# A change to a kernel

A Trainium2 kernel in raw Bass. Each change is traced through the code before it is run; then its result is given, and at the end why.

## The inputs

From the reference program:

~~~python
D_MODEL = 1024
BATCH = 1
SEQ = 256
DEPTH = 2
D_MIX = D_MODEL
D_FF = 2816
NSA_HEADS = 8
NSA_KV_GROUPS = 2
NSA_HEAD_DIM = 64
NSA_GROUP_SIZE = NSA_HEADS // NSA_KV_GROUPS
NSA_OUT = NSA_HEADS * NSA_HEAD_DIM
NSA_KV_DIM = NSA_KV_GROUPS * NSA_HEAD_DIM
CMP_BLOCK = 32
CMP_STRIDE = 16
SLC_BLOCK = 64
SLC_TOPK = 8
WINDOW = 512
Q_BLOCK = 128
POOL_WINDOWS = (2, 4, 8, 16)
POOL_GROUPS = 4
POOL_GROUP_DIM = 64
POOL_DIM = POOL_GROUPS * POOL_GROUP_DIM
GLA_HEADS = 4
GLA_KEY_DIM = 32
GLA_VAL_DIM = 64
GLA_GATE_RANK = 16
GLA_TAU = 16.0
GLA_CHUNK = 64
GLA_QK = GLA_HEADS * GLA_KEY_DIM
GLA_OUT = GLA_HEADS * GLA_VAL_DIM
IN_SPLITS = (NSA_OUT, NSA_KV_DIM, NSA_KV_DIM, NSA_KV_DIM, NSA_KV_DIM, NSA_KV_DIM, NSA_KV_DIM,
             3 * NSA_HEADS, POOL_DIM, GLA_QK, GLA_QK, GLA_OUT, GLA_GATE_RANK, GLA_OUT)
D_IN = NSA_OUT + 6 * NSA_KV_DIM + 3 * NSA_HEADS + POOL_DIM + 2 * GLA_QK + 2 * GLA_OUT + GLA_GATE_RANK
ALPHA = (2.0 * DEPTH) ** 0.25
LN_EPS = 1e-5
def setup_inputs(seed=0):
    out = dict(first_inputs(seed))
    for name, value in second_inputs(seed + 1).items():
        if name != "x":
            out[name + "_2"] = value
    return out
def setup_inputs(seed=0):
    import zlib
    import numpy as np
    out = dict(_drawn_inputs(seed))
    spreads = {}
    factors = {'cmp_pe': 3.684,
     'gla_ba': 3.363,
     'gla_norm_g': 3.501,
     'ada_b_2': 2.834,
     'ln_mix_b_2': 3.331,
     'ln_ffn_g_2': 8.388,
     'ln_ffn_b_2': 9.415,
     'mlstm_conv_b_2': 4.379,
     'mlstm_norm_w_2': 35.122,
     'mlstm_skip_2': 42.294,
     's5_lambda_re_2': 64.0,
     's5_lambda_im_2': 54.36,
     's5_b_re_2': 47.824,
     's5_b_im_2': 63.448,
     's5_c_re_2': 63.232,
     's5_c_im_2': 49.792,
     's5_log_dt_2': 40.752,
     's5_b_glu_2': 23.86,
     'ln_mix_g_2': 3.007}
    for name, (base, spread) in spreads.items():
        noise = np.random.default_rng([zlib.crc32(name.encode()), seed]).standard_normal(out[name].shape)
        drawn = base * np.exp(spread * noise) if base else spread * noise
        out[name] = __import__('jax').numpy.asarray(drawn.astype(out[name].dtype))
    for name, factor in factors.items():
        out[name] = (out[name] * factor).astype(out[name].dtype)
    return out
~~~

## The kernel

This version passes the check below. Parts that the changes do not touch are left out, as marked.

~~~python
from contextlib import ExitStack
import numpy as np
import concourse.bass as bass
from concourse import mybir
F32 = mybir.dt.float32
F32R = mybir.dt.float32r
U32 = mybir.dt.uint32
ALU = mybir.AluOpType
ACT = mybir.ActivationFunctionType
AX_X = mybir.AxisListType.X
P = 128
SEQ = 256
NT = SEQ // P
D = 1024
KD = D // P
DEPTH = 2
D_FF = 2816
CHUNK = 512
# ... lines 19 to 26 left out
HEADS, HD, GROUPS = 8, 64, 2
REP = HEADS // GROUPS
# ... lines 29 to 31 left out
GLA_H, GLA_K, GLA_V, GLA_CHUNK, GLA_TAU = 4, 32, 64, 64, 16.0
# ... lines 33 to 36 left out
IN_PANELS = [(1560, 512), (2072, 272), (0, 512), (512, 384), (896, 408), (1304, 256)]
# ... lines 38 to 49 left out
SLOTS = 4
SLOT = KD * CHUNK
# ... lines 52 to 84 left out
    at, cols, start = {}, [], 0
    for name, a in parts.items():
        a = np.asarray(a, np.float32)
        at[name] = (start, a.shape[1])
# ... lines 89 to 93 left out
        self.sem, self.value = sem, 0
# ... lines 95 to 99 left out
class Events:
    def __init__(self, sem, names):
        self.sem, self.names = sem, list(names)
        self.at = {n: i + 1 for i, n in enumerate(self.names)}
        assert len(self.at) == len(self.names)
        self.made = 0
    def inc(self, name, rep=0):
        assert self.at[name] + rep * len(self.names) == self.made + 1, (name, self.names[self.made % len(self.names)])
        self.made += 1
        return self.sem, 1
    def after(self, name, rep=0):
        return self.sem, rep * len(self.names) + self.at[name]
class Panel:
    def __init__(self, slot, landed, over, before):
        self.slot, self.landed, self.over, self.before = slot, landed, over, before
class Ring:
    def __init__(self, freed):
        self.freed, self.uses, self.landed = freed, [0] * (SLOTS + 1), [[0, 0] for _ in range(SLOTS + 1)]
        self.over, self.next = [[None, None] for _ in range(SLOTS + 1)], 0
    def take(self, slot=None, dmas=1, over=None):
        if slot is None:
            slot = self.next
            self.next = (slot + 1) % SLOTS
        self.landed[slot][0] += 16 * dmas
        if over is None:
            self.uses[slot] += 1
            over = self.freed[slot], self.uses[slot]
        before, self.over[slot] = self.over[slot], [over, over]
        return Panel(slot, self.landed[slot][0], over, [b for i, b in enumerate(before) if b is not None and b not in before[:i]])
    def take_place(self, place, over):
        slot, at = divmod(place, 2)
        self.landed[slot][at] += 16
        before, self.over[slot][at] = self.over[slot][at], over
# ... lines 133 to 135 left out
        self.place, self.landed, self.before = place, landed, before
TAIL = SLOTS
# ... lines 138 to 145 left out
HALF = SLOT // 2
UPPERS = 3
# ... lines 148 to 153 left out
def program(nc, A, out, const_at, stages, ctx):
    def sb(name, shape, dt=F32):
        return ctx.enter_context(nc.sbuf_tensor(name, shape, dt))
    def sem(name):
        return ctx.enter_context(nc.semaphore(name))
    psum = ctx.enter_context(nc.psum_tensor("psum", [P, 8, 512], F32))
# ... lines 160 to 173 left out
    cols_b = sb("cols_b", [P, 110])
# ... lines 175 to 185 left out
    over = sb("over", [1, 1], mybir.dt.int32)
# ... lines 187 to 193 left out
    with ExitStack() as named:
        ring, tail, xT, z, arena = (named.enter_context(nc.sbuf_tensor(n, shape, F32)) for n, shape in places)
    ring_r, tail_r, xT_r, z_r, arena_r = (sb(n + "_r", shape, F32R) for n, shape in places)
    class Carve:
        def __init__(self, start=0, end=ARENA, of=None):
            self.at, self.end, self.of = start, end, arena if of is None else of
        def take(self, *dims, parts=P):
            n = int(np.prod(dims))
            v = self.of[0:parts, self.at:self.at + n]
            self.at += n
            assert self.at <= self.end, (self.at, self.end)
            if len(dims) == 1:
                return v
            names = "abcd"[:len(dims)]
            return v.rearrange(f"p ({' '.join(names)}) -> p {' '.join(names)}", **dict(zip(names[1:], dims[1:])))
    cv = Carve()
# ... lines 210 to 226 left out
    acc_done = sem("acc_done")
# ... lines 228 to 250 left out
    mixP = Events(sem("mix_pe"), ["gv", "gr", "ga", "gqk", "pre", "q0", "q1", "kdT", "at", "kskw", "dS", "kcvc", "vs", "vwgl",
                                  "gla0", "gla1", "s0", "s1", "cmp1", "t0", "t1", "v0", "s2", "v1", "s3", "cmp2", "sc",
                                  "t2", "u", "s4", "v2", "pool1", "t3", "pool2", "v3", "s5", "pcT", "oC", "t4", "oc0",
                                  "v4", "t5", "oc1", "wo0"])
    mixA = Events(sem("mix_act"), ["ga", "abs", "ex", "ln1", "eb", "enb", "ekd", "sr", "q0", "q1", "kdT", "kskw", "vs", "vw",
                                   "gates", "sq0", "sq1", "ss_std", "e0", "e1", "pT0", "pT1", "g1", "e2", "e3", "pT2",
                                   "pc_exp", "u", "pool1", "pT3", "e4", "pool2", "pcT", "oC", "oT0", "pT4", "e5", "pT5",
                                   "oT1"])
    mixV = Events(sem("mix_dve"), ["gqk", "gl_v", "gl_b", "gl_dd", "gv", "gl_kd", "at", "s_blk", "zc", "ss", "m0", "m1", "oC0",
                                   "oC1", "p0", "p1", "pT0", "pT1", "m2", "g1rep", "m3", "kcT", "vblk", "p2", "pc_bias",
                                   "pc_sub", "pT2", "p3", "pc", "m4", "pT3", "p4", "m5", "pT4", "p5", "pT5"])
# ... lines 262 to 267 stand in the diff
    mlP = Events(sem("ml_pe"), [f"in{j}" for j in range(9)] + ["reps"] + [f"in{j}" for j in range(9, 16)] +
                 ["gates", "v0", "v1", "gsel"] + [f"v{j}" for j in range(2, 8)] + ["F"] + [f"q{j}" for j in six] +
                 ["abc", "q6", "q7", "S0", "S1", "T0", "T1"] + [f"n{j}" for j in eight] + [f"h{i}" for i in turned] +
                 ["wo0", "wo1", "wo2"])
    mlA = Events(sem("ml_act"), ["up0", "up1", "xh0", "xh1"] + [n for j in eight for n in (f"up{j + 2}", f"in{j}")] +
# ... lines 273 to 275 left out
    mlV = Events(sem("ml_dve"), ["lo0", "xl0", "xl1", "lo1", "bd_v", "spread"] +
# ... lines 277 to 281 left out
    mlG = Events(sem("ml_pool"), ["zeros"] + [f"y{i}" for i in turned])
# ... lines 283 to 311 left out
    def s5_dve_order():
# ... lines 313 to 321 left out
        return names + ["xl0", f"y{KD - 2}", "low0", f"y{KD - 1}", "xl1", "low1", "bias_low"] + [f"low{i}" for i in range(2, 8)]
    s5P = Events(sem("s5_pe"), [f"bt{i}" for i in range(4)] + s5_pe_order() +
                 ["gate00", "gate01", "val00", "val01", "gate10", "val10", "gate11", "val11"])
    s5A = Events(sem("s5_act"), ["dt", "mag", "abs", "cos", "mag2"] + [f"bt{i}" for i in range(4)] + s5_act_order() +
                 ["ones", "bias", "up0", "up1", "up2", "gelu1", "xh1", "up3", "sig00", "sig01"] +
                 [f"up{i}" for i in range(4, 8)] + ["sig10", "sig11"])
    s5V = Events(sem("s5_dve"), ["lam_dt", "turn", "b_wide", "b_next"] + s5_dve_order())
    s5G = Events(sem("s5_pool"), ["ct_clear"] + [n for k in range(KD) for n in (f"x{2 * k}", f"x{2 * k + 1}", f"c{k}")])
    rg = Ring(ring_freed)
    PN = {}
    def plan_ffn(key):
        base = FFN_HALVES * (5 if key == "moe" else key)
        for i in range(FFN_HALVES):
            PN[key, i] = rg.take_place(PLACE_OF[i], (halves_used, base + i + 1))
        PN[key, "upper"] = [rg.take(slot, dmas=0, over=(halves_used, base + FFN_HALVES)) for slot in (3, TAIL)]
        rg.next = 2
    STRIDE = {}
    for st in stages:
        if st.startswith("ffn"):
# ... lines 341 to 347 stand in the diff
                PN["mix", l, "in", i] = rg.take(i % 3, dmas=HEADS if i == Q_PANEL else 1, over=mixP.after(PANEL_END[i], l))
            PN["mix", l, "out", 0] = rg.take(1, dmas=GROUPS + 1, over=mixP.after("wo0", l))
            PN["mix", l, "out", 1] = rg.take(2, dmas=GROUPS + 1, over=(acc_done, 1 + l))
        elif st == "mlstm":
            for i in range(8):
                PN["ml", "in", i] = rg.take(i % 3, over=mlP.after(f"in{2 * i + 1}"))
            PN["ml", "upper"] = [rg.take(slot, dmas=0, over=mlP.after("in15")) for slot in (3, TAIL)]
            rg.next = 0
            for name, slot, last_use in (("bd", 0, "q7"), ("s", 2, "h00")):
                PN["ml", "scratch_" + name] = rg.take(slot, dmas=0, over=mlP.after(last_use))
            for i, slot in enumerate((3, 0, 1, 2)):
                PN["ml", "out", i] = rg.take(slot, over=mlP.after(f"wo{i}") if i < 3 else (acc_done, 3))
        elif st == "s5":
            for name in "sx":
                PN["s5", "scratch_" + name] = rg.take(dmas=0, over=s5P.after("y7") if name == "x" else s5G.after(f"x{S5_UNITS - 1}"))
            for i in range(4):
                PN["s5", "glu", i] = rg.take(i, over=s5P.after(("gate01", "val01", "gate11", "val11")[i]))
        elif st == "moe":
            MOE_BEFORE = [list(o) for o in rg.over]
            before = [list(n) for n in rg.landed]
            plan_ffn("moe")
            STRIDE["landed"] = [[b - a for a, b in zip(was, now)] for was, now in zip(before, rg.landed)]
            for i in range(PLACES):
                sem_, n = rg.over[i // 2][i % 2]
                PN["moe", i].before = sem_, n - FFN_HALVES
    def slot_of(pn):
        return tail if pn.slot == TAIL else ring[:, pn.slot, :]
    def landed(pn):
        return ring_landed[pn.slot], pn.landed
    def landed_half(pn, e=None):
        slot, at = divmod(pn.place, 2)
        n = pn.landed if e is None else e * STRIDE["landed"][slot][at] + pn.landed
        return (ring_landed, half_landed)[at][slot], n
    def place(pn, of=None):
        slot, at = divmod(pn.place, 2)
        return (ring if of is None else of)[:, slot, at * HALF:(at + 1) * HALF]
    def panel(pn, k, w, first=0):
        return slot_of(pn)[:, first:first + k * w].rearrange("p (k w) -> p k w", w=w)
    def load_panel(sp, pn, pieces):
        for freed, n in pn.before:
            sp.wait_ge(freed, n)
        for dst, src in pieces:
            sp.dma_start(dst, src).then_inc(ring_landed[pn.slot], 16)
    def load_half(sp, pn, src, e=None):
        if pn.before is not None:
            freed, n = pn.before
            sp.wait_ge(freed, n if e is None else e * FFN_HALVES + n)
# ... lines 395 to 449 left out
    def columns_act(act):
        act.wait_ge(param_cols, 4)
        act.copy(cols_a[:, :], psum[:, 0, 0:120]).then_inc(param_ready, 1)
        act.copy(cols_b[:, :], psum[:, 1, 0:110]).then_inc(param_ready, 1)
        act.copy(lam[:, :], psum[:, 2, 0:96]).then_inc(param_ready, 1)
        act.copy(pe_col[:, :, :], psum[:, 3, 0:4 * CMP_BLOCK].rearrange("p (v j) -> p v j", v=4)).then_inc(param_ready, 1)
        act.wait_ge(param_ready, 4)
        act.activation(cond[:, :], cols_b[:, 96:104], ACT.Silu).then_inc(param_ready, 1)
# ... lines 458 to 493 left out
    def copy_xT_act(act, q, t):
        for b in range(2):
# ... lines 496 to 499 left out
            act.copy(dst, psum[:, i, :].rearrange("p (k n) -> p k n", k=4)).then_inc(xT_ready, 1)
# ... lines 501 to 518 left out
    def split_xT_dve(dve, q, t):
        for b in range(2):
# ... lines 521 to 523 left out
            dve.tensor_tensor(xT_r[:, part[0], part[1]], psum[:, i, :].rearrange("p (k n) -> p k n", k=4),
                              xh[:, t, part[0], :], ALU.subtract).then_inc(xl_ready, 1)
    def split_u_act(act, n, t):
        act.wait_ge(xT_ready, 4 * (7 if n == 0 else 9) + 2 * (t + 1))
        act.copy(xh[:, t, :, :], xT[:, :, t * P:(t + 1) * P]).then_inc(xh_ready, 1)
    def split_u_dve(dve, n, t):
        part = slice(t * P, (t + 1) * P)
        dve.wait_ge(xh_ready, NT * n + t + 1)
        dve.tensor_tensor(xT_r[:, :, part], xT[:, :, part], xh[:, t, :, :], ALU.subtract).then_inc(xl_ready, 2)
# ... lines 533 to 613 left out
    cv = Carve(of=arena_r)
    hT = cv.take(FT, SEQ)
    hTl = cv.take(FT, SEQ)
    cv = Carve(cv.at)
# ... lines 618 to 622 left out
    cv = Carve(ada_w_end - 2 * HALF)
# ... lines 624 to 630 left out
    xh = z_r[:, :, :].rearrange("p t (k n) -> p t k n", k=KD)
    upper = [ring_r[:, 3, 0:HALF], ring_r[:, 3, HALF:], tail_r[:, :]]
    cv = Carve(of=arena_r)
# ... lines 634 to 637 left out
    cv = Carve(cv.at)
    pick = cv.take(NT, P)
    spread = cv.take(NT, P)
    cv = Carve(cv.at, of=arena_r)
# ... lines 642 to 645 left out
    class Pass:
# ... lines 647 to 666 left out
        def before(self, g, lag=2):
# ... lines 668 to 690 left out
    def ffn_pe(pe, r):
# ... lines 692 to 697 left out
        def half_up(i):
            kind, c, j = half_of(i)
            low = place(PN[key, i], ring_r)
# ... lines 701 to 705 left out
            low = low.rearrange("p (k n) -> p k n", n=w)
# ... lines 707 to 761 left out
        def last_halves():
            q = [q for q in FFN_OF if FFN_OF[q] == r.n][0]
            last = range(FFN_HALVES - UPPERS, FFN_HALVES)
            for t in range(tiles):
                for i in last:
# ... lines 767 to 770 left out
                    low = place(PN[key, i], ring_r).rearrange("p (f n) -> p f n", n=D)
# ... lines 772 to 782 left out
        def half_down(i):
            f0 = half_of(i)[1]
            low = place(PN[key, i], ring_r)
            pe.wait_ge(lower_ready, r.halves + (i + 1))
            up_ = upper[i % UPPERS].rearrange("p (f n) -> p f n", n=D)
            low = low.rearrange("p (f n) -> p f n", n=D)
# ... lines 789 to 864 left out
    def upper_act(act, r, i):
        act.wait_ge(*landed_half(PN[r.key, i], r.e))
        before = PN[r.key, "upper"][i // 2].before if r.e is None and i < UPPERS else []
# ... lines 868 to 872 left out
        act.copy(upper[i % UPPERS], place(PN[r.key, i])).then_inc(upper_ready, 1)
    def lower_dve(dve, r, i):
        raw, low = place(PN[r.key, i]), place(PN[r.key, i], ring_r)
        dve.wait_ge(upper_ready, r.halves + (i + 1))
        dve.tensor_tensor(low, raw, upper[i % UPPERS], ALU.subtract).then_inc(lower_ready, 1)
# ... lines 878 to 920 left out
    def ffn_dve(dve, step, r):
# ... lines 922 to 934 left out
        def lower_h(c):
            nf = CHUNKS[c][1] // P
            for t in range(tiles):
                part = slice(4 * c, 4 * c + nf), slice(t * P, (t + 1) * P)
                dve.wait_ge(hT_ready, r.first + (tiles * c + t + 1))
                dve.tensor_tensor(r.hTl[:, part[0], part[1]],
                                  r.banks(c, t)[0][:, 0:nf * P].rearrange("p (f n) -> p f n", f=nf),
                                  r.hT[:, part[0], part[1]], ALU.subtract).then_inc(hL_ready, 1)
# ... lines 943 to 979 left out
    def ada(dve, step, n, c, j):
# ... lines 981 to 986 left out
        sums = ada_acc[:, j * (CHUNK // 2):(j + 1) * (CHUNK // 2)]
# ... lines 988 to 998 left out
    def mod_out(dve, n, c, sums):
# ... lines 1000 to 1008 left out
        else:
            bias = cols_b[:, l * 48 + a * 4:l * 48 + a * 4 + 4]
            dve.scalar_tensor_tensor(mod_col[:, l, v, part * 4:part * 4 + 4], sums[:, 0:4],
                                     1.0 if v in (1, 4) else 0.0, bias, ALU.add, ALU.add).then_inc(mod_ready, 1)
    def load_ada(pool, i):
        l, a = divmod(i, 12)
        for j in range(2):
            if i > 0:
                pool.wait_ge(ada_ready, 2 * i - 1 + j)
            c0 = a * CHUNK + j * (CHUNK // 2)
            pool.dma_start(ada_w[:, j, :, :], rows(A["ada_w_2"][l])[:, :, c0:c0 + CHUNK // 2]).then_inc(ada_landed[j], 16)
    def gate_pool(pool, n):
        for c in range(NC):
# ... lines 1022 to 1028 left out
            if v in (2, 5):
                j = 2 * (2 * l + v // 3) + part
                pool.wait_ge(mod_ready, i + 1)
                pool.dma_start(gate_dram[j // 2:j // 2 + 1, part * CHUNK:(part + 1) * CHUNK],
                               gate_row[0:1, j % 2, :]).then_inc(gate_stored, 16)
    cv = Carve()
    qT = cv.take(REP, SEQ)
    kT = cv.take(2, SEQ)
    vv = cv.take(2, NT, P)
    gates = cv.take(NT, 3 * HEADS)
    zc = cv.take(2, 2, SEQ)
    g1 = cv.take(2, CMP_STRIDE)
    g1rep = cv.take(HEADS, CMP_STRIDE)
# ... lines 1042 to 1047 stand in the diff
    sr = cv.take(NT, GLA_H * GLA_V)
    gl_min, gl_abs, gl_b, gl_eb, gl_enb, gl_ekd = (cv.take(SEQ) for _ in range(6))
    gl_q, gl_k, gl_kd = (cv.take(SEQ) for _ in range(3))
    kdT = cv.take(NT, P)
    s_blk = cv.take(4, GLA_H * GLA_V)
# ... lines 1053 to 1056 left out
    oC = cv.take(NT, GLA_H * GLA_V)
    pooledT = cv.take(2, SEQ)
    pieces_at = cv.at
    pT = cv.take(2, 2 * CHUNK)
    p_sb = cv.take(2, 2 * CHUNK)
    pc = cv.take(NT, HEADS, CMP_STRIDE)
    pc_max = cv.take(NT * HEADS)
    pc_sum = cv.take(NT * HEADS)
    pcT = cv.take(NT, P)
    nmax = cv.take(6, HEADS)
    rsum = cv.take(6, HEADS)
    o_w = cv.take(6, HEADS)
# ... lines 1069 to 1075 stand in the diff
        at, views = 0, []
        for i, first, w in PIECES[c]:
            views.append(mix_upper[c % 3][:, at:at + KD * w].rearrange("p (k w) -> p k w", w=w))
            at += KD * w
        return views
    def raw_pieces(l, c, of=None):
        views = []
        for i, first, w in PIECES[c]:
            slot = (ring if of is None else of)[:, PN["mix", l, "in", i].slot, 0:KD * IN_PANELS[i][1]]
            views.append(slot.rearrange("p (k w) -> p k w", w=IN_PANELS[i][1])[:, :, first:first + w])
        return views
    def mix_high_act(act, l, c):
        for i, first, w in PIECES[c]:
            act.wait_ge(*landed(PN["mix", l, "in", i]))
        if c < 2:
            act.wait_ge(mod_done, (2 * l + 1) * NC)
        elif c == 2:
            for b in PN["mix", l, "upper"].before:
# ... lines 1094 to 1096 left out
        for high, raw in zip(upper_pieces(c), raw_pieces(l, c)):
            ins = act.copy(high, raw)
        ins.then_inc(*mixH.inc(f"hi{c}", l))
    def mix_low_dve(dve, l, c):
        dve.wait_ge(*mixH.after(f"hi{c}", l))
        for high, raw, low in zip(upper_pieces(c), raw_pieces(l, c), raw_pieces(l, c, ring_r)):
            ins = dve.tensor_tensor(low, raw, high, ALU.subtract)
        ins.then_inc(*mixL.inc(f"lo{c}", l))
    def mix_split_x_dve(dve, q, t):
        for b in range(2):
            i = 2 * t + b
            part = slice(4 * b, 4 * b + 4), slice(t * P, (t + 1) * P)
# ... lines 1109 to 1114 stand in the diff
        w = rows(A["w_in"][l])
        for i, (c0, n) in enumerate(IN_PANELS):
            if i == 3:
                pn = PN["mix", l, "w1"]
# ... lines 1119 to 1121 left out
            pn = PN["mix", l, "in", i]
            if i == Q_PANEL:
                dst = panel(pn, KD, n).rearrange("p k (r g d) -> p k r g d", r=REP, g=GROUPS)
                src = w[:, :, 0:n].rearrange("p k (g r d) -> p k g r d", g=GROUPS, r=REP)
                load_panel(sp, pn, [(dst[:, :, r, g, :], src[:, :, g, r, :]) for r in range(REP) for g in range(GROUPS)])
            else:
                load_panel(sp, pn, [(panel(pn, KD, n), w[:, :, c0:c0 + n])])
        for i in range(2):
            pn = PN["mix", l, "out", i]
            cols = slice(i * CHUNK, (i + 1) * CHUNK)
            attended = A["w_out"][l][0:NSA, cols].rearrange("(g r d) n -> g d r n", g=GROUPS, r=REP)
            dst = panel(pn, KD, CHUNK)
            load_panel(sp, pn, [(dst[g * HD:(g + 1) * HD, 0:REP, :], attended[g]) for g in range(GROUPS)] +
                       [(dst[:, REP:KD, :], rows(A["w_out"][l])[:, REP:KD, cols])])
# ... lines 1136 to 1140 left out
    def mix_acc(t):
        first = 0 if t == 0 else 6
        return psum[:, first:first + 2, :].rearrange("p b n -> p (b n)")
    def mix_pe(pe, l, q):
        def features(dst, c, j, first, m):
            pe.wait_ge(*mixL.after(f"lo{c}", l))
            high, low = upper_pieces(c)[j], raw_pieces(l, c, ring_r)[j]
            cols = slice(first, first + m)
            by_tile = dst.rearrange("p (t n) -> p t n", t=NT)
            for k in range(KD):
                pe.matmul(by_tile, high[:, k, cols], xh[:, :, k, :], start=k == 0, stop=False)
                pe.matmul(by_tile, low[:, k, cols], xh[:, :, k, :], start=False, stop=False)
                mm = pe.matmul(dst, high[:, k, cols], xT_r[:, k, :], start=False, stop=k == KD - 1)
            return mm
        def tokens(dst, c, j, first, m, t):
            pe.wait_ge(*mixL.after(f"lo{c}", l))
            high, low = upper_pieces(c)[j], raw_pieces(l, c, ring_r)[j]
            cols = slice(first, first + m)
            for k in range(KD):
                pe.matmul(dst, xh[:, t, k, :], high[:, k, cols], start=k == 0, stop=False)
                pe.matmul(dst, xh[:, t, k, :], low[:, k, cols], start=False, stop=False)
            if c == 0:
                pe.wait_ge(*mixX.after(f"x{2 * t + 1}", l))
            for k in range(KD):
                mm = pe.matmul(dst, xT_r[:, k, t * P:(t + 1) * P], high[:, k, cols], start=False, stop=k == KD - 1)
# ... lines 1166 to 1182 left out
        def turn_p(i):
            t, b, r0, nr, nk, at = unit(i)
            pe.wait_ge(*mixV.after(f"p{i}", l))
            for g in range(GROUPS):
                for j in range(nr):
                    for kt in range(t + 1):
                        from_, to = g * CHUNK + j * nk + kt * P, kt * nr * P + j * P
                        mm = pe.transpose(bank(at + g)[:, to:to + P], p_sb[:, i % 2, from_:from_ + P], ident)
            mm.then_inc(*mixP.inc(f"t{i}", l))
        def values(i):
# ... lines 1193 to 1196 left out
            for kt in range(t + 1):
                for g in range(GROUPS):
                    from_ = g * CHUNK + kt * nr * P
                    mm = pe.matmul(bank(1 + 2 * t)[group_rows(g), cols], vv[:, b, kt, g * HD:(g + 1) * HD],
                                   pT[:, i % 2, from_:from_ + nr * P], start=i == 0, stop=True, skip_group_check=True)
            return mm
        def compressed(t):
            for r in range(REP):
                mm = pe.matmul(bank(1 + 2 * t)[:, r * P:(r + 1) * P], vblk[:, r, :, :].rearrange("p g d -> p (g d)"),
# ... lines 1206 to 1217 stand in the diff
        tokens(half(4, 0), 0, 0, 0, 256, 0)
        tokens(half(5, 0), 1, 0, 16, 256, 0)
        turn_x(pe, q, 1)
        wait_xT(pe, q)
# ... lines 1222 to 1228 left out
        for r in range(REP):
# ... lines 1230 to 1248 left out
        for n, dst in enumerate((half(5, 1), half(4, 0), half(5, 0))):
# ... lines 1250 to 1277 left out
        w1 = PN["mix", l, "w1"]
        pe.wait_ge(*landed(w1))
# ... lines 1280 to 1303 left out
        pe.wait_ge(*mixV.after("oC1", l))
# ... lines 1305 to 1335 left out
        mm.then_inc(*mixP.inc("pool2", l))
# ... lines 1337 to 1346 left out
        mm.then_inc(*mixP.inc("oC", l))
        turn_p(4)
        compressed(0)
        pe.wait_ge(*mixA.after("oT0", l))
# ... lines 1351 to 1357 left out
        pe.wait_ge(*mixA.after("oT1", l))
        mixed(1, 0, range(KD)).then_inc(*mixP.inc("wo0", l))
        mixed(1, 1, range(KD)).then_inc(acc_done, 1)
    def mix_act(act, step, l):
        mix_high_act(act, l, 3)
        act.wait_ge(*mixP.after("ga", l))
        act.copy(gaT[0:16, :], bank(0)[0:16, 0:SEQ]).then_inc(*mixA.inc("ga", l))
# ... lines 1365 to 1378 left out
        for i in range(2):
            act.wait_ge(*mixP.after(f"q{i}", l))
            act.mul(qT[:, 2 * i:2 * i + 2, :], bank(6 + i).rearrange("p (r n) -> p r n", r=2), HD ** -0.5)\
# ... lines 1382 to 1386 left out
        act.copy(kdT[:, :, :], bank(5)[:, 0:256].rearrange("p (t c) -> p t c", t=NT)).then_inc(*mixA.inc("kdT", l))
        mix_high_act(act, l, 7)
        act.wait_ge(*mixP.after("kskw", l))
        act.copy(kT[:, :, :], bank(6).rearrange("p (b n) -> p b n", b=2)).then_inc(*mixA.inc("kskw", l))
        act.wait_ge(*mixP.after("vs", l))
        act.copy(vv[:, 0], bank(7)[:, 0:256].rearrange("p (t d) -> p t d", t=NT)).then_inc(*mixA.inc("vs", l))
        act.wait_ge(*mixP.after("vwgl", l))
        vwgl = bank(0).rearrange("p (t c) -> p t c", t=NT)
        act.copy(vv[:, 1], vwgl[:, :, 0:P]).then_inc(*mixA.inc("vw", l))
# ... lines 1396 to 1412 left out
        def copy_p(i):
            at = 4 + 2 * (i % 2)
            act.wait_ge(*mixP.after(f"t{i}", l))
            if i >= 2:
                act.wait_ge(*mixP.after(f"v{i - 2}", l))
# ... lines 1418 to 1434 stand in the diff
        act.activation(pc[:, :, :, :], pc[:, :, :, :], ACT.Exp).then_inc(*mixA.inc("pc_exp", l))
        act.wait_ge(*mixP.after("u", l))
        act.copy(u_sb[:, :, :], bank(3).rearrange("p (t c) -> p t c", t=NT)).then_inc(*mixA.inc("u", l))
# ... lines 1438 to 1455 stand in the diff
    def mix_dve(dve, step, l):
        def link(ins):
            ins.then_inc(*step.one())
            dve.wait_ge(*step.now())
# ... lines 1460 to 1464 left out
        dve.tensor_scalar(gl_min, bank(0)[:, SEQ:2 * SEQ], cols_b[:, 108 + l:109 + l], None, ALU.add)\
# ... lines 1466 to 1469 left out
        link(dve.scalar_tensor_tensor(gl_min, gl_min, 0.0, gl_abs, ALU.min, ALU.subtract))
# ... lines 1471 to 1473 left out
        dve.tensor_tensor(gl_ekd.rearrange("p (n c) -> p n c", c=GLA_CHUNK),
                          b4[:, :, GLA_CHUNK - 1:GLA_CHUNK].to_broadcast([P, 4, GLA_CHUNK]), b4, ALU.subtract)\
# ... lines 1476 to 1494 left out
        for n, (of, first) in enumerate(((5, SEQ), (4, 0), (5, 0))):
            for hh in range(GLA_H):
                part, cols = slice(hh * GLA_K, (hh + 1) * GLA_K), slice(hh * GLA_V, (hh + 1) * GLA_V)
                dS = bank(of)[part, first:first + SEQ][:, cols]
# ... lines 1499 to 1538 left out
        def copy_p(i):
# ... lines 1540 to 1542 left out
            dve.tensor_copy(pT[:, i % 2, CHUNK:2 * CHUNK], bank(5 + 2 * (i % 2))).then_inc(*mixV.inc(f"pT{i}", l))
# ... lines 1544 to 1548 left out
        for t in range(NT):
            link(dve.tensor_tensor(oC[:, t, :].rearrange("p (h d) -> p h d", d=GLA_V),
                                   bank(1 + 2 * t)[:, 0:256].rearrange("p (h d) -> p h d", d=GLA_V),
                                   ss[:, t, :].unsqueeze(2).to_broadcast([P, GLA_H, GLA_V]), ALU.mult))
            dve.tensor_tensor(oC[:, t, :], oC[:, t, :], sr[:, t, :], ALU.mult).then_inc(*mixV.inc(f"oC{t}", l))
        probs(0)
        probs(1)
# ... lines 1556 to 1561 stand in the diff
        largest(3)
        dve.wait_ge(*mixP.after("cmp2", l))
        dve.tensor_copy(kcT, bank(0)[:, 64:64 + CMP_STRIDE]).then_inc(*mixV.inc("kcT", l))
        dve.tensor_tensor(vblk[:, :, :, :].rearrange("p r g d -> p g r d"),
                          bank(0)[:, P:2 * P].rearrange("p (g d) -> p g d", g=GROUPS).unsqueeze(2)
# ... lines 1567 to 1572 stand in the diff
            first = 0 if g else SEQ
            ins = dve.tensor_tensor(
                pc[:, :, g * REP:(g + 1) * REP, :],
                bank(2 * g)[:, first:first + P].rearrange("p (t r n) -> p t r n", t=NT, r=REP),
                const("cmp_bias").rearrange("p (t n) -> p t n", t=NT).unsqueeze(2).to_broadcast([P, NT, REP, CMP_STRIDE]),
# ... lines 1578 to 1582 left out
        dve.tensor_tensor(pcf, pcf, pc_max.unsqueeze(2).to_broadcast([P, NT * HEADS, CMP_STRIDE]), ALU.subtract)\
# ... lines 1584 to 1591 left out
        link(dve.tensor_scalar(pc_sum, pc_sum, 0.5, None, ALU.max))
        link(dve.reciprocal(pc_sum, pc_sum))
        each = pc_sum.rearrange("p (t g r) -> p t g r", t=NT, g=GROUPS)
        link(dve.tensor_tensor(each, each, gate[:, :, 0, :, :], ALU.mult))
        dve.tensor_tensor(pcf, pcf, pc_sum.unsqueeze(2).to_broadcast([P, NT * HEADS, CMP_STRIDE]), ALU.mult)\
# ... lines 1597 to 1607 stand in the diff
        pool.wait_ge(mix_params_landed, NMIX[0])
        pool.tensor_copy(mask_r, const("causal"))
        pool.tensor_copy(ident_r, ident)
        pool.memset(g1[:, :, :], 0.0).then_inc(*mixG.inc("zeros", l))
# ... lines 1612 to 1614 left out
    cv = Carve()
# ... lines 1616 to 1653 left out
    def mlstm_sp(sp):
        w = rows(A["mlstm_w_in_2"][0])
        for i in range(8):
            pn = PN["ml", "in", i]
            load_panel(sp, pn, [(panel(pn, KD, CHUNK), w[:, :, i * CHUNK:(i + 1) * CHUNK])])
        for i in range(4):
            pn = PN["ml", "out", i]
            load_panel(sp, pn, [(panel(pn, 4, D), rows(A["mlstm_w_out_2"][0])[:, 4 * i:4 * i + 4, :])])
    ml_upper = [ring_r[:, 3, c0:c0 + HALF].rearrange("p (k n) -> p k n", k=KD) for c0 in (0, HALF)]
    ml_xh = tail_r[:, :].rearrange("p (k n) -> p k n", k=KD)
    def ml_half(j, of=None):
        w = (ring if of is None else of)[:, PN["ml", "in", j // 2].slot, :].rearrange("p (k n) -> p k n", k=KD)
        return w[:, :, (j % 2) * 2 * P:(j % 2 + 1) * 2 * P]
    def ml_upper_act(act, j):
        if j % 2 == 0:
            act.wait_ge(*landed(PN["ml", "in", j // 2]))
# ... lines 1670 to 1674 left out
        act.copy(ml_upper[j % 2], ml_half(j)).then_inc(*mlA.inc(f"up{j}"))
    def ml_lower_dve(dve, j):
        dve.wait_ge(*mlA.after(f"up{j}"))
        dve.tensor_tensor(ml_half(j, ring_r), ml_half(j), ml_upper[j % 2], ALU.subtract).then_inc(*mlV.inc(f"lo{j}"))
    def ml_split_act(act):
# ... lines 1680 to 1682 left out
        for b in range(2):
            part = slice(4 * b, 4 * b + 4)
            act.copy(ml_xh[:, part, :], xT[:, part, :]).then_inc(*mlA.inc(f"xh{b}"))
    def ml_split_dve(dve):
        for b in range(2):
            part = slice(4 * b, 4 * b + 4)
            dve.wait_ge(*mlA.after(f"xh{b}"))
            dve.tensor_tensor(xT_r[:, part, :], xT[:, part, :], ml_xh[:, part, :], ALU.subtract)\
               .then_inc(*mlV.inc(f"xl{b}"))
    def mlstm_pe(pe):
# ... lines 1693 to 1708 left out
        for j in range(2 * NP2):
            dst = fill_bank(f"in{j}")
            pe.wait_ge(*mlV.after(f"lo{j}"))
            low = ml_half(j, ring_r)
            for i in range(2):
                cols, dst_i = slice(i * P, (i + 1) * P), dst[:, i * SEQ:(i + 1) * SEQ]
                for k in range(KD):
                    if j == 0 and i == 0 and k % 4 == 0:
                        pe.wait_ge(*mlA.after(f"xh{k // 4}"))
# ... lines 1718 to 1807 left out
        def mixed_out(t, i):
            pn = PN["ml", "out", i]
            pe.wait_ge(*landed(pn))
# ... lines 1811 to 1830 left out
        mixed_out(1, 3).then_inc(acc_done, 1)
    def mlstm_act(act, step):
# ... lines 1833 to 1836 left out
        for j in range(NP2):
            ml_upper_act(act, j + 2)
            act.copy(xm[:, 2 * j:2 * j + 2, :], out_of(j, f"in{j}", j)).then_inc(*mlA.inc(f"in{j}"))
# ... lines 1840 to 1849 left out
        act.copy(gate_parts, bank(4)[:, 0:SEQ]).then_inc(*mlA.inc("parts"))
# ... lines 1851 to 1856 left out
        for j in range(NP2):
            act.copy(ml_q[:, 2 * j:2 * j + 2, :], out_of(j, f"q{j}", j)).then_inc(*mlA.inc(f"q{j}"))
# ... lines 1859 to 1866 left out
        for t in range(NT):
            act.wait_ge(*mlP.after(f"T{t}"))
            act.copy(sdT[t], ml_turned(t)).then_inc(*mlA.inc(f"T{t}"))
# ... lines 1870 to 2033 left out
    cv = Carve()
    rot = cv.take(2, 2, QUAD, PAIRS)
    glu_xh = Carve(cv.at, of=arena_r).take(KD, SEQ)
    cv = Carve(2 * HALF)
# ... lines 2038 to 2058 left out
    cv = Carve(ada_w_end)
    lam_dt, turn, l_mag, l_sin, l_cos, l_abs, l_kr, l_ki, l_den, l_t1, l_t2, l_mag2, l_lr, l_kr2, l_ki2 = (
        cv.take(S5_T) for _ in range(15))
# ... lines 2062 to 2077 left out
    def s5_discrete_dve(dve, step):
# ... lines 2079 to 2085 left out
        dve.tensor_tensor(turn, l_t1, l_t2, ALU.subtract).then_inc(*s5V.inc("turn"))
# ... lines 2087 to 2118 left out
        ins = dve.tensor_tensor(wide[:, part, :, :, :], b_t1.unsqueeze(2).to_broadcast([P, S5_T, 2, S5_H]), own, ALU.mult)
# ... lines 2120 to 2137 left out
    def s5_sp(sp):
        sp.wait_ge(halves_used, 5 * FFN_HALVES)
        for i, part in enumerate(("re", "im")):
            src = A[f"s5_c_{part}_2"][0].rearrange("(t g) h p -> (g h) t p", g=KD)
            for copy in range(2):
                sp.dma_start(c_nat[:, i, :, copy * S5_P:(copy + 1) * S5_P], src).then_inc(c_landed, 16)
# ... lines 2144 to 2151 left out
    def s5_pool(pool, step):
# ... lines 2153 to 2157 left out
        for n in range(S5_UNITS):
# ... lines 2159 to 2173 left out
            pool.tensor_tensor(after[:, 1:3], after[:, 1:3], c_part, ALU.subtract).then_inc(*s5G.inc(f"c{k}"))
    def s5_act(act, step):
# ... lines 2176 to 2214 left out
        def copy_kernel(k):
            act.wait_ge(*s5P.after(f"kb{k}"))
            act.copy(kernel_0[:, k % 2, :], bank(7)[:, SEQ:SEQ + P]).then_inc(*s5A.inc(f"kc{k}"))
# ... lines 2218 to 2238 left out
        act.copy(glu_ones, ones[0:1, :]).then_inc(*s5A.inc("ones"))
        act.wait_ge(bias_landed, 16)
        act.copy(bias_hi, z_row[0:1, :]).then_inc(*s5A.inc("bias"))
# ... lines 2242 to 2253 left out
    def gelu(act, half):
# ... lines 2255 to 2257 left out
        act.activation(xT[:, part, :], xT[:, part, :], ACT.Gelu_apprx_tanh).then_inc(*s5A.inc(f"gelu{half}"))
        act.wait_ge(*s5A.after(f"gelu{half}"))
        act.copy(glu_xh[:, part, :], xT[:, part, :]).then_inc(*s5A.inc(f"xh{half}"))
# ... lines 2261 to 2265 left out
    def glu_upper_act(act, i, freed):
        if freed is not None:
            act.wait_ge(*freed)
        act.wait_ge(*landed(PN["s5", "glu", i // 2]))
        act.copy(glu_high(i), glu_place(i, ring)).then_inc(*s5A.inc(f"up{i}"))
    def glu_lower_dve(dve, i):
        dve.wait_ge(*s5A.after(f"up{i}"))
        dve.tensor_tensor(glu_place(i, ring_r), glu_place(i, ring), glu_high(i), ALU.subtract).then_inc(*s5V.inc(f"low{i}"))
# ... lines 2274 to 2277 left out
    def s5_dve(dve, step):
# ... lines 2279 to 2286 left out
        def angle(k):
            dve.wait_ge(*s5A.after(f"phase{k}"))
            dve.scalar_tensor_tensor(phase, whole, ROUND, phase, ALU.subtract, ALU.subtract).then_inc(*s5V.inc(f"angle{k}"))
# ... lines 2290 to 2294 left out
        for n in range(S5_UNITS):
# ... lines 2296 to 2306 left out
            dve.tensor_tensor(bu[:, 0], cosines[:, 1], bu[:, 0], ALU.subtract).then_inc(*s5V.inc(f"in{n}"))
# ... lines 2308 to 2320 left out
        def low_x(half):
            part = slice(KD // 2 * half, KD // 2 * (half + 1))
            dve.wait_ge(*s5A.after(f"xh{half}"))
            dve.tensor_tensor(xT_r[:, part, :], xT[:, part, :], glu_xh[:, part, :], ALU.subtract).then_inc(*s5V.inc(f"xl{half}"))
# ... lines 2325 to 2331 left out
        dve.tensor_tensor(bias_low, z_row[0:1, :], bias_hi, ALU.subtract).then_inc(*s5V.inc("bias_low"))
# ... lines 2333 to 2368 left out
    def s5_pe(pe):
# ... lines 2370 to 2441 left out
        def value(p, t, half, x_low, w_low, first=False):
            of = xT_r if x_low else glu_xh
# ... lines 2444 to 2474 left out
        for p, tiles in ((1, (0, 1)), (2, (0,)), (3, (0,)), (2, (1,)), (3, (1,))):
            for t in tiles:
# ... lines 2477 to 2480 left out
                for half in range(2):
                    pe.wait_ge(*s5V.after(f"low{2 * p + half}"))
# ... lines 2483 to 2508 left out
    def route_dve(dve, step):
# ... lines 2510 to 2532 left out
        dve.tensor_tensor(r_e, r_v2, r_v1, ALU.subtract).then_inc(routed, 1)
# ... lines 2534 to 2540 left out
        dve.tensor_scalar(over[:, :], r_total[0:1, 0, :], float(P), None, ALU.is_gt).then_inc(over_ready, 1)
# ... lines 2542 to 2596 left out
    def gathered_act(act, e, parts=(0, 1)):
        for part in parts:
            act.wait_ge(xu_ready, 2 * e + part + 1)
            act.copy(xg[:, 4 * part:4 * part + 4, :], xu[:, 4 * part:4 * part + 4, :]).then_inc(xgh_ready, 1)
    def gathered_lower_dve(dve, e, parts=(0, 1)):
        for part in parts:
            ks = slice(4 * part, 4 * part + 4)
# ... lines 2604 to 2622 left out
    def lower_y_dve(dve, e, half):
        cols = slice(half * 512, (half + 1) * 512)
        dve.wait_ge(half_copied, 2 * e + (half + 1))
        dve.tensor_tensor(y_low[:, cols], acc(0, half), y_part[:, cols], ALU.subtract).then_inc(half_lowered, 1)
# ... lines 2627 to 2632 left out
    def copy_spread(act, e):
        act.wait_ge(spread_turned, e + 1)
        act.copy(scatter, bank(6)[:, 0:NT * P]).then_inc(spread_copied, 1)
# ... lines 2636 to 2642 left out
    def expert_act(act, e):
        r = Pass("moe", 1, e)
        ffn_act(act, r)
        for half in range(2):
            act.wait_ge(*((half_done, e + 1) if half == 0 else (halves_used, r.halves + FFN_HALVES)))
            act.copy(y_part[:, half * 512:(half + 1) * 512], acc(0, half)).then_inc(half_copied, 1)
# ... lines 2649 to 2730 left out
        for st, earlier, later in zip(stages, [""] + stages, stages[1:] + [""]):
# ... lines 2732 to 2806 left out
        for st, earlier, later in zip(stages, [""] + stages, stages[1:] + [""]):
# ... lines 2808 to 2884 left out
        for st, earlier, later in zip(stages, [""] + stages, stages[1:] + [""]):
# ... lines 2886 to 2938 left out
~~~

## The check

Each version is built for the chip and then run in the instruction-level simulator with its race detector on. The run must end, and the outputs must be finite and agree with the reference within bounds. A version can fail by a data race, a semaphore race, a deadlock, NaN or inf, wrong values, a read of memory that it has not written, or a refusal by the build. The simulator fills memory that was never written with NaN and refuses most reads of bytes that still belong to an earlier tile. The race detector takes semaphore waits and drains, with what follows from them, as order. Queue order serves between TensorE's matmuls and transposes, except in the row-tile case below; on another engine it does not order a compute instruction's write after an earlier compute instruction's read, whatever the distance. It also counts as data races, when nothing orders them, two engines on one PSUM bank and 32-partition quadrant, reads included; two matmuls from different row tiles of one tiling mode into one bank and quadrant; and two Pool instructions in which different Q7 cores both read or both write the same 16 partitions, the cores being counted from each operand's start partition. A wait on an engine's compute instruction covers its earlier compute instructions. Most reads of SBUF or PSUM bytes last written under another tensor's name are refused, padding included.

## Change 1, to the kernel above

~~~diff
--- before.py
+++ after.py
@@ -262,6 +262,9 @@
     mixH = Events(sem("mix_high"), [f"hi{c}" for c in range(len(PIECES))])
     mixL = Events(sem("mix_low"), [f"lo{c}" for c in range(len(PIECES))])
     mixX = Events(sem("mix_x_low"), [f"x{i}" for i in range(4)])
+    outH = Events(sem("mix_out_high"), [f"w{i}" for i in range(4)])
+    outL = Events(sem("mix_out_low"), [f"w{i}" for i in range(4)])
+    mixedL = Events(sem("mix_mixed_low"), ["pool2", "oC", "oT0", "oT1"])
     mixG = Events(sem("mix_pool"), ["zeros", "sr"])
     eight = range(8)
     turned = [f"{t}{i}" for t in range(NT) for i in range(4)]
@@ -341,7 +344,7 @@
             plan_ffn(int(st[3:]))
         elif st.startswith("mix"):
             l = int(st[3:])
-            PN["mix", l, "upper"] = rg.take(TAIL, dmas=0, over=mixP.after("u", l))
+            PN["mix", l, "upper"] = rg.take(TAIL, dmas=0, over=(acc_done, 1 + l))
             for i in range(len(IN_PANELS)):
                 if i == 3:
                     PN["mix", l, "w1"] = rg.take(3, dmas=4, over=mixP.after("cmp1", l))
@@ -1042,6 +1045,7 @@
     kcT = cv.take(CMP_STRIDE)
     vblk = cv.take(REP, GROUPS, HD)
     u_sb = cv.take(NT, 256)
+    out_at = cv.at
     gqk = cv.take(2, SEQ)
     gv = cv.take(NT, GLA_H * GLA_V)
     gaT = cv.take(SEQ)
@@ -1069,7 +1073,6 @@
     cv = Carve(cv.at, of=arena_r)
     mask_r = cv.take(2 * P)
     ident_r = cv.take(P)
-    oT = xT
     UNITS = [(0, 0, 0, REP), (0, 1, 0, REP)] + [(1, b, r, 2) for b in range(2) for r in (0, 2)]
     mix_upper = [arena_r[:, pieces_at:pieces_at + HALF], arena_r[:, pieces_at + HALF:pieces_at + HALF + KD * 280], tail_r[:, :]]
     def upper_pieces(c):
@@ -1109,6 +1112,24 @@
             dve.wait_ge(xT_ready, 4 * q + i + 1)
             dve.tensor_tensor(xT_r[:, part[0], part[1]], psum[:, i, :].rearrange("p (k n) -> p k n", k=4),
                               xh[:, t, part[0], :], ALU.subtract).then_inc(*mixX.inc(f"x{i}", MIX_OF[q]))
+    out_upper = [arena_r[:, out_at + j * HALF:out_at + (j + 1) * HALF].rearrange("p (k n) -> p k n", n=CHUNK) for j in range(3)] + \
+                [tail_r[:, :].rearrange("p (k n) -> p k n", n=CHUNK)]
+    def out_half(l, j, of=None):
+        slot = (ring if of is None else of)[:, PN["mix", l, "out", j // 2].slot, (j % 2) * HALF:(j % 2 + 1) * HALF]
+        return slot.rearrange("p (k n) -> p k n", n=CHUNK)
+    def out_high_act(act, l, j):
+        act.wait_ge(*landed(PN["mix", l, "out", j // 2]))
+        if j < 3:
+            act.wait_ge(*mixP.after("gla1", l))
+            act.wait_ge(*mixV.after("oC1", l))
+        else:
+            for b in PN["mix", l, "upper"].before:
+                act.wait_ge(*b)
+            act.wait_ge(*mixP.after("u", l))
+        act.copy(out_upper[j], out_half(l, j)).then_inc(*outH.inc(f"w{j}", l))
+    def out_low_dve(dve, l, j):
+        dve.wait_ge(*outH.after(f"w{j}", l))
+        dve.tensor_tensor(out_half(l, j, ring_r), out_half(l, j), out_upper[j], ALU.subtract).then_inc(*outL.inc(f"w{j}", l))
     def bank(i):
         return psum[:, i, :]
     def mix_sp(sp, l):
@@ -1206,12 +1227,16 @@
                                pcT[:, t, :], start=False, stop=True, skip_group_check=True)
             mm.then_inc(*mixP.inc(f"oc{t}", l))
         def mixed(t, i, ks):
-            po = PN["mix", l, "out", i]
-            if ks[0] == 0:
-                pe.wait_ge(*landed(po))
+            dst = mix_acc(t)[:, i * CHUNK:(i + 1) * CHUNK]
+            pe.wait_ge(*outL.after(f"w{2 * i + ks[-1] // 4}", l))
             for k in ks:
-                mm = pe.matmul(mix_acc(t)[:, i * CHUNK:(i + 1) * CHUNK], oT[:, k, t * P:(t + 1) * P],
-                               panel(po, KD, CHUNK)[:, k, :], start=k == 0, stop=k == KD - 1)
+                high, low = out_upper[2 * i + k // 4][:, k % 4, :], out_half(l, 2 * i + k // 4, ring_r)[:, k % 4, :]
+                pe.matmul(dst, xh[:, t, k, :], high, start=k == 0, stop=False)
+                pe.matmul(dst, xh[:, t, k, :], low, start=False, stop=False)
+            pe.wait_ge(*mixedL.after(f"oT{t}", l))
+            for k in ks:
+                mm = pe.matmul(dst, xT_r[:, k, t * P:(t + 1) * P], out_upper[2 * i + k // 4][:, k % 4, :],
+                               start=False, stop=k == KD - 1)
             return mm
         pe.wait_ge(mix_params_landed, NMIX[0])
         pe.wait_ge(xT_ready, 4 * q + 2)
@@ -1418,17 +1443,19 @@
             act.copy(pT[:, i % 2, 0:CHUNK], bank(at)).then_inc(*mixA.inc(f"pT{i}", l))
         def copy_o(t):
             act.wait_ge(*mixP.after(f"oc{t}", l))
-            act.copy(oT[:, 0:REP, t * P:(t + 1) * P], bank(1 + 2 * t).rearrange("p (r n) -> p r n", r=REP))\
+            act.copy(xh[:, t, 0:REP, :], bank(1 + 2 * t).rearrange("p (r n) -> p r n", r=REP))\
                .then_inc(*mixA.inc(f"oT{t}", l))
         exps(0)
         exps(1)
         copy_p(0)
         copy_p(1)
+        out_high_act(act, l, 0)
         act.wait_ge(*mixP.after("cmp1", l))
         act.wait_ge(*mixG.after("zeros", l))
         act.activation(g1[:, :, 0:N_CMP], bank(0)[:, 0:2 * CMP_STRIDE].rearrange("p (v n) -> p v n", v=2)[:, :, 0:N_CMP],
                        ACT.Gelu_apprx_tanh).then_inc(*mixA.inc("g1", l))
         exps(2)
+        out_high_act(act, l, 1)
         exps(3)
         copy_p(2)
         act.wait_ge(*mixV.after("pc_sub", l))
@@ -1438,18 +1465,20 @@
         act.wait_ge(*mixP.after("pool1", l))
         act.copy(pooledT[:, :, :], bank(0).rearrange("p (i n) -> p i n", i=2)).then_inc(*mixA.inc("pool1", l))
         copy_p(3)
+        out_high_act(act, l, 2)
         exps(4)
         act.wait_ge(*mixP.after("pool2", l))
         for i in range(2):
-            ins = act.mul(oT[:, 4 + i, :], bank(0)[:, i * SEQ:(i + 1) * SEQ], cols_b[:, 104 + 2 * l + i:105 + 2 * l + i])
+            ins = act.mul(xh[:, :, 4 + i, :], bank(0)[:, i * SEQ:(i + 1) * SEQ].rearrange("p (t n) -> p t n", t=NT), cols_b[:, 104 + 2 * l + i:105 + 2 * l + i])
         ins.then_inc(*mixA.inc("pool2", l))
         act.wait_ge(*mixP.after("pcT", l))
         act.copy(pcT[:, :, :], bank(2)[:, 0:256].rearrange("p (t c) -> p t c", t=NT)).then_inc(*mixA.inc("pcT", l))
         act.wait_ge(*mixP.after("oC", l))
-        act.copy(oT[:, 6:8, :].rearrange("p j (t n) -> p t j n", t=NT), bank(2).rearrange("p (t j n) -> p t j n", t=NT, j=2))\
+        act.copy(xh[:, :, 6:8, :], bank(2).rearrange("p (t j n) -> p t j n", t=NT, j=2))\
            .then_inc(*mixA.inc("oC", l))
         copy_o(0)
         copy_p(4)
+        out_high_act(act, l, 3)
         exps(5)
         copy_p(5)
         copy_o(1)
@@ -1556,6 +1585,7 @@
         copy_p(0)
         copy_p(1)
         largest(2)
+        out_low_dve(dve, l, 0)
         dve.wait_ge(*mixA.after("g1", l))
         dve.tensor_copy(g1rep[:, :, :], g1[:, 1, :].unsqueeze(1).to_broadcast([P, HEADS, CMP_STRIDE]))\
            .then_inc(*mixV.inc("g1rep", l))
@@ -1567,6 +1597,7 @@
                           .to_broadcast([P, GROUPS, REP, HD]),
                           const("head_rows").rearrange("p (g r) -> p g r", g=GROUPS).unsqueeze(3)
                           .to_broadcast([P, GROUPS, REP, HD]), ALU.mult).then_inc(*mixV.inc("vblk", l))
+        out_low_dve(dve, l, 1)
         probs(2)
         dve.wait_ge(*mixP.after("sc", l))
         for g in range(GROUPS):
@@ -1597,11 +1628,29 @@
            .then_inc(*mixV.inc("pc", l))
         largest(4)
         copy_p(3)
+        out_low_dve(dve, l, 2)
         probs(4)
         largest(5)
+        dve.wait_ge(*mixA.after("pool2", l))
+        for i in range(2):
+            ins = dve.scalar_tensor_tensor(xT_r[:, 4 + i, :].rearrange("p (t n) -> p t n", t=NT),
+                                           bank(0)[:, i * SEQ:(i + 1) * SEQ].rearrange("p (t n) -> p t n", t=NT),
+                                           cols_b[:, 104 + 2 * l + i:105 + 2 * l + i], xh[:, :, 4 + i, :], ALU.mult, ALU.subtract)
+        ins.then_inc(*mixedL.inc("pool2", l))
+        dve.wait_ge(*mixA.after("oC", l))
+        dve.tensor_tensor(xT_r[:, 6:8, :].rearrange("p j (t n) -> p t j n", t=NT),
+                          bank(2).rearrange("p (t j n) -> p t j n", t=NT, j=2), xh[:, :, 6:8, :], ALU.subtract)\
+           .then_inc(*mixedL.inc("oC", l))
+        def low_o(t):
+            dve.wait_ge(*mixA.after(f"oT{t}", l))
+            dve.tensor_tensor(xT_r[:, 0:REP, t * P:(t + 1) * P], bank(1 + 2 * t).rearrange("p (r n) -> p r n", r=REP),
+                              xh[:, t, 0:REP, :], ALU.subtract).then_inc(*mixedL.inc(f"oT{t}", l))
+        low_o(0)
         copy_p(4)
         probs(5)
+        out_low_dve(dve, l, 3)
         copy_p(5)
+        low_o(1)
     def mix_pool(pool, step, l):
         pool.memset(s_blk[:, :, :], 0.0)
         pool.memset(at_sb[:, :, :, :], 0.0)
~~~

### Trace

1. Hunks in order.
- Three `Events` are added: `outH` w0..w3 (ACT), `outL` w0..w3 (DVE), and `mixedL` pool2, oC, oT0, oT1 (DVE).
- The tail's owner is now freed at `(acc_done, 1 + l)` instead of at `u`.
- `out_at` marks the arena offset of `gqk`, and `oT = xT` goes.
- `out_upper` is 3 x HALF floats of the arena from `out_at`, plus the tail. `out_half`, `out_high_act` and `out_low_dve` are new.
- `mixed` becomes a three-term split product: xh·high, xh·low, xT_r·high.
- ACT writes the mixed features into `xh`, with four `out_high_act` calls.
- DVE gets four `out_low_dve` calls and writes the low parts of the features into `xT_r`, reading banks 0, 2, 1 and 3 again.

2. Event order. ACT issues w0 (before g1), w1 (after exps(2)), w2 (after copy_p(3)) and w3 (after copy_p(4)). DVE issues w0 (before g1rep), w1 (before probs(2)), w2 (after copy_p(3)) and w3 (after probs(5)). `mixedL` goes pool2, oC, oT0, oT1. Every `inc` assertion therefore holds.

3. Can ACT hang at `out_high_act(act, l, 0)`, which stands before g1? It needs out panel 0, in slot 1. The previous owner of slot 1 is input panel 4, columns 896 to 1303, which are key/value and gate columns. Panel 5 (1304, 256) is the pool input and sits in slot 5 % 3 = 2. So slot 1 does not hold `u`'s weights. `PANEL_END` itself is not printed, but the kv/gate features end by `vwgl`, before cmp1. Panel out 1 waits for slot 2. Its first reader is `out_high_act(2)`, after ACT's own `u` copy, so no cycle appears.

4. Waits of w0..w2: `gla1` and `oC1`. `oC1` is incremented on DVE before probs(0), ahead of `out_low_dve(0)`. w3 waits for `u`, already past on PE. DVE's `low_o(0)` waits oT0, ACT's `copy_o(0)` waits oc0, and PE's `compressed(0)` comes before any `mixed`. `probs(5)` precedes `out_low_dve(3)`, and its inputs come from earlier PE work (s5). A tile-0 `mixed(0, 1, ...)` waiting on w3 can be met without t5. No deadlock is found.

5. Does `out_upper` overwrite live arena data? It covers 3 x 2048 = 6144 floats from `out_at`. Printed takes: gqk 512, gv 512, gaT 256, sr 512, six gl_ 1536, three gl_ 768, kdT 256, s_blk 1024. That makes 5376. `at_sb` and others stand in unprinted lines, then oC 512 and pooledT 512. The region ends before `pieces_at`, since 5376 + 1024 = 6400 already exceeds 6144, so pT and p_sb are clear. oC is clear if the unprinted takes reach 768 floats; the four-dimensional `at_sb` makes that plausible, but it cannot be totalled. The GLA operands are last read by gla1 on PE and by oC1 on DVE, and both are waited for.

6. The tail: `mix_upper[2]` is last read by the projections up to `u`, and w3 waits for `u`. The next owner waits for acc_done 1 + l, which `mixed(1, 1)` increments after the last read of `out_upper[3]`.

7. `xh` and `xT_r`: PE's last projection reads end by `u`. ACT's first new xh write waits mixP `pool2`, later than `u`. DVE's first xT_r write waits mixA `pool2`. Within `mixed`, the xh reads follow the printed `mixA.after("oT0")` and `("oT1")` waits, which cover the earlier pool2 and oC writes on ACT. The xT_r reads follow `mixedL.after(f"oT{t}")`.

8. Operands: the new `scalar_tensor_tensor` takes one PSUM tensor, one SBUF tensor and a [P, 1] column, which is legal. `tensor_tensor` also has one PSUM input. The names match: low weights are written and read as ring_r, high ones as arena_r or tail_r. The arithmetic gives (high + low) products minus the low·low term, so the values should agree.

9. PSUM. Bank 2: DVE reads it after mixA `oC`, and no printed later PE write in this stage targets it. Bank 3: `low_o(1)` reads it after oT1, and `mixed(1, ...)` uses banks 6 and 7. Bank 1: `low_o(0)` reads it, and `mixed(0, 1, ...)` writes it. If that call takes all of k, the wait there is outL w{2 + 7//4} = w3, which DVE issues after `low_o(0)`, and bank 1 is closed.

10. Bank 0: `mix_acc(0)` starts at bank 0, so `mixed(0, 0, ...)` writes it. The new DVE instruction `bank(0)[:, i * SEQ:(i + 1) * SEQ]` of mixedL `pool2` reads the same bank on all partitions. Which wait keeps PE's first write behind that read? In `mixed`, `outL.after(f"w{2 * i + ks[-1] // 4}")` gives w1 at most (w0 for a first half). DVE issues w1 before probs(2), long before the mixedL reads, so this proves nothing. The wait on `mixedL.after("oT0")` would prove it, but stands after the xh·high and xh·low matmuls have already written bank 0 with start at k = 0.

11. Do other waits order it? `pe.wait_ge(*mixA.after("oT0", l))` covers ACT through `copy_o(0)`. On its path from pool2 to there ACT waits only for mixP (pool2, pcT, oC, oc0), never for mixedL. `turn_p(4)` waits p4, which DVE issues before the mixedL block. A wait for pT4 or p5 would cover it, since DVE issues `copy_p(4)` and `probs(5)` after `low_o(0)`. These belong to values(4) and turn_p(5), in the unprinted lines after the oT0 wait. That oT0 wait serves only tile 0's `mixed`; values(4) writes bank 3 and does not need it. The printed position points to `mixed(0, 0, ...)` following it at once, though the lines themselves are not visible.

12. Formerly only ACT read bank 0 there, and oT0 covered that. The Trainium skill's PSUM page states that two engines on one bank and quadrant at once collide, and that they need a semaphore between them. The added DVE reader of bank 0 has no such guard on the visible path.

13. Weighing: hang, naming, legality and values close or look sound. The arena overlap with oC remains open but unlikely. The strongest suspicion is PE's first tile-0 matmul into bank 0 against DVE's `pool2` low read, unordered unless the hidden lines put values(4) or turn_p(5) first. The forecast is a data race.

Verdict before the run: it fails with a data race (chance of passing: 33 in 100).

### Result

The version failed with a data race.

~~~text
PsumBankConflict: PSUM bank conflict (core 0): PE WRITE(psum) and the earlier DVE READ(psum) both use PSUM bank 0, partitions 0-31, and nothing orders them: the earlier instruction is DVE instruction #277 and engine PE is only synchronized with DVE instructions through #274.
Prior Instruction I-4145 : DVE TensorScalarPtr out=[dt.float32r@xT_r_set+1280:[[2048, 128], [1, 256]]] in=[dt.float32@psum_set+256:[[4096, 128], [1, 256]], dt.float32@cols_b_set+105:[[110, 128], [1, 1]], dt.float32r@z_r_set+640:[[2048, 128], [1024, 2], [1, 128]]] op0=AluOpType.mult reverse0=False op1=AluOpType.subtract reverse1=False apply_transpose=False is_tensor_scalar_addr=False is_scalar_tensor_tensor=True is_tensor_tensor_scan=False negate_second_output=False  update:S[mix_mixed_low]++1
Current Instruction I-9135 :  PE Matmult wait:S[mix_out_low]>=2 out=[dt.float32@psum_set:[[4096, 128], [1, 512]]] in=[dt.float32r@arena_r_set+4320:[[18480, 128], [1, 512]], dt.float32r@z_r_set:[[2048, 128], [1, 128]]] start_tensor_calc=True stop_tensor_calc=False tile_size=(128, 128) tile_position=(0, 0) 
~~~

## Trying a fix

Step 10 found it: I-9135 is `mixed(0, 0, ...)`'s opening write to bank 0, waiting only for `mix_out_low` 2 (w1). I-4145, DVE #277, is the i = 1 `mixedL` pool2 read; PE knows DVE through #274. The `mixedL` wait must precede the first matmul.

~~~diff
--- before.py
+++ after.py
@@ -1229,4 +1229,5 @@
         def mixed(t, i, ks):
             dst = mix_acc(t)[:, i * CHUNK:(i + 1) * CHUNK]
+            pe.wait_ge(*mixedL.after(f"oT{t}", l))
             pe.wait_ge(*outL.after(f"w{2 * i + ks[-1] // 4}", l))
             for k in ks:
@@ -1234,5 +1235,4 @@
                 pe.matmul(dst, xh[:, t, k, :], high, start=k == 0, stop=False)
                 pe.matmul(dst, xh[:, t, k, :], low, start=False, stop=False)
-            pe.wait_ge(*mixedL.after(f"oT{t}", l))
             for k in ks:
                 mm = pe.matmul(dst, xT_r[:, k, t * P:(t + 1) * P], out_upper[2 * i + k // 4][:, k % 4, :],
~~~

For tile 0 the moved wait covers DVE through `low_o(0)`, so the reads of banks 0, 2 and 1 precede PE's writes; tile 1 gains the same for bank 3. No new deadlock arises: the same call already needed this wait, and PE signals nothing between the two positions. No count or space changes. The arena overlap between `out_upper[2]` and `oC`, which rests on left-out takes, remains the main risk. Chance of passing: 82 in 100.

The patched version passed the check.

The pass confirms the ordering; the patched version was not run on a chip. The patch cures the fault but adds order: `mixedL` `pool2` suffices for bank 0, whereas tile 0's `xh` products now wait for `low_o(0)`, and tile 1's for `low_o(1)`, giving up that overlap. "tile 1 gains the same for bank 3" is false: `mixed(1, ...)` writes banks 6 and 7. Bank 1 was already covered by w3 if the left-out call for it takes all of k, as step 9 assumed.

## Why change 1 failed

The rule is in the Trainium skill's PSUM page: two engines on one bank and quadrant at once raise `PSUM_COLLISION`, and colliding reads mostly return wrong data. Before the change only ACT read bank 0 there, and the wait for `mixA` `oT0` covered that read. ACT never waits for `mixedL`, so that wait does not reach the new DVE reader. A chip would be exposed whenever the two overlap, and also if PE writes first, since the DVE read would then find matmul sums in place of the pooled values; not run.

The trace in hindsight. The forecast was right. Steps 10 to 12 decided it, and they hold.

Step 11 rested on left-out lines: the place of `mixed(0, 0, ...)` after the `oT0` wait was inferred. The message bears out what mattered, that no DVE wait on PE's path reached as far as `low_o(0)` or pT4.

Step 5 left the overlap of `out_upper` with oC open. The patched version passes with the same layout, which settles that doubt, and the doubts about hangs and values, for the simulator only.

To carry over. When a change gives another engine an access to a PSUM bank that a later matmul reuses, check that a wait covering that access stands before the first matmul into that bank and quadrant, not merely before the matmuls that use the result.
